# A change to a kernel

A Trainium2 kernel in raw Bass for eight cores. Each change is traced through the code before it is run; then its result is given, and at the end why.

## The inputs

From the reference program:

~~~python
D_MODEL = 1024
BATCH = 1
SEQ = 2048
DEPTH = 1
CHUNK = 64
CONV_WIDTH = 3
D_CONV = D_MODEL
CONV_GROUPS = 16
HEAD_DIM = 64
N_Q_HEADS = 16
N_KV_HEADS = 2
GQA_GROUP = N_Q_HEADS // N_KV_HEADS
D_ATTN = N_Q_HEADS * HEAD_DIM
D_KV = N_KV_HEADS * HEAD_DIM
WINDOW = 128
WINDOW_CHUNKS = WINDOW // CHUNK
RMS_EPS = 1e-6
NEG_INF = -1e30
SPLIT_SIZES = (D_CONV, D_CONV, D_CONV, D_CONV,
               D_ATTN, D_KV, D_KV, D_ATTN,
               D_MODEL, D_MODEL)
SPLIT_POINTS = tuple(int(v) for v in np.cumsum(SPLIT_SIZES)[:-1])
D_IN_PROJ = int(sum(SPLIT_SIZES))
kernel_name = "hybrid_shortconv_swa_sink_gated_merge"
_drawn_inputs = setup_inputs
def setup_inputs(seed: int = 0) -> dict:
    key = jax.random.key(seed)
    ks = jax.random.split(key, 10)
    x = jax.random.normal(ks[0], (BATCH, SEQ, D_MODEL), jnp.float32)
    norm_pre = 1.0 + 0.05 * jax.random.normal(ks[1], (DEPTH, D_MODEL), jnp.float32)
    w_in = jax.random.normal(ks[2], (DEPTH, D_MODEL, D_IN_PROJ), jnp.float32) * D_MODEL ** -0.5
    conv_w = jax.random.normal(ks[3], (DEPTH, CONV_WIDTH, D_CONV), jnp.float32) * CONV_WIDTH ** -0.5
    sinks = 0.5 * jax.random.normal(ks[4], (DEPTH, N_Q_HEADS), jnp.float32)
    w_proj_a = jax.random.normal(ks[5], (DEPTH, D_CONV, D_MODEL), jnp.float32) * D_CONV ** -0.5
    w_proj_b = jax.random.normal(ks[6], (DEPTH, D_ATTN, D_MODEL), jnp.float32) * D_ATTN ** -0.5
    w_out = jax.random.normal(ks[7], (DEPTH, D_MODEL, D_MODEL), jnp.float32) * D_MODEL ** -0.5
    norm_post = 1.0 + 0.05 * jax.random.normal(ks[8], (DEPTH, D_MODEL), jnp.float32)
    return {"x": x, "norm_pre": norm_pre, "w_in": w_in, "conv_w": conv_w, "sinks": sinks,
            "w_proj_a": w_proj_a, "w_proj_b": w_proj_b, "w_out": w_out, "norm_post": norm_post}
def setup_inputs(seed=0):
    import zlib
    import numpy as np
    out = dict(_drawn_inputs(seed))
    spreads = {}
    factors = {'sinks': 8.0}
    for name, (base, spread) in spreads.items():
        noise = np.random.default_rng([zlib.crc32(name.encode()), seed]).standard_normal(out[name].shape)
        drawn = base * np.exp(spread * noise) if base else spread * noise
        out[name] = __import__('jax').numpy.asarray(drawn.astype(out[name].dtype))
    for name, factor in factors.items():
        out[name] = (out[name] * factor).astype(out[name].dtype)
    return out
~~~

## The kernel

This version passes the check below. Parts that the changes do not touch are left out, as marked.

~~~python
from contextlib import ExitStack
import numpy as np
import concourse.bass as bass
from concourse import mybir
CORES = 8
P = 128
D = 1024
KT = D // P
SEQ = 2048
T = SEQ // CORES
NT = T // P
CHUNK = 64
NC = T // CHUNK
HALO = CHUNK
TH = HALO + T
HD = 64
NH = 16
GROUPS = 2
PAIRS = NH // 2
CW = 3
TC = T + CW - 1
SCALE = HD ** -0.5
EPS = 1e-6
NEG = -1e30
WIDE = 512
# ... lines 26 to 35 stand in the diff
    + [(kind, 0) for kind in ("q", "zb", "xa", "c", "za", "b")]
    + [(kind, 1) for kind in ("xa", "c", "za", "b", "q", "zb")]
    + [(kind, c) for c in range(NWIDE) for kind in ("ga", "pa")]
    + [(kind, c) for c in range(NWIDE) for kind in ("gb", "pb")]
)
TOKEN_MAJOR = ("ga", "pa", "gb", "pb")
JOBS, FIRST_JOB, PIECES = [], [], []
for chunk, (kind, at) in enumerate(CHUNKS):
# ... lines 44 to 51 stand in the diff
    else:
        JOBS += [(kind, at * 4 + n, first, n) for n in range(4)]
        PIECES += [chunk] * 4
FIRST_JOB.append(len(JOBS))
JOB = {(kind, tile): j for j, (kind, tile, _, _) in enumerate(JOBS)}
OUT_PIECE = len(PIECES)
# ... lines 58 to 77 stand in the diff
    ((2, 3, 4, 5, 6, 8, 9), (5, 6, 7, 8, 8, 10, 11), (8, 9, 10, 11, 11, 12, 13), (10, 11, 12, 13, 13, 14, 15))]
VALUE_STEPS = [tuple(PAIR_STEPS[s][-1] + n for n in (2, 4, 5)) for s in (1, 3)] + [
    (PAIR_STEPS[5][-1] + 1, PAIR_STEPS[5][-1] + 2, PAIR_STEPS[5][-1] + 3),
    (PAIR_STEPS[7][-1], PAIR_STEPS[7][-1] + 1, PAIR_STEPS[7][-1] + 2)]
SCORES_AFTER, MAX_AT, EXP_AT, SUM_AT, PROBS_AT, TURN_AFTER, TURNED_AT = (
# ... lines 83 to 102 stand in the diff
    ACT, ALU, AX = mybir.ActivationFunctionType, mybir.AluOpType, mybir.AxisListType
    def dram(name, shape, kind="ExternalInput"):
# ... lines 105 to 111 stand in the diff
    out = dram("out", [NT, P, D], kind="ExternalOutput")
    ctx = ExitStack()
    def sb(name, shape, dt=f32):
        return ctx.enter_context(nc.sbuf_tensor(name, shape, dt))
    def sem(name):
        return ctx.enter_context(nc.semaphore(name))
    w_raw = sb("w_raw", [P, RAW, PIECE])
    w_hi, w_lo = sb("w_hi", [P, RING, PIECE], f32r), sb("w_lo", [P, RING, PIECE], f32r)
    h_hi, h_lo = sb("h_hi", [P, KT, TH], f32r), sb("h_lo", [P, KT, TH], f32r)
    ua_hi, ua_lo = sb("ua_hi", [P, KT, T], f32r), sb("ua_lo", [P, KT, T], f32r)
    m_hi, m_lo = ua_hi, ua_lo
    ub_hi, ub_lo = sb("ub_hi", [P, KT, T], f32r), sb("ub_lo", [P, KT, T], f32r)
    queries = sb("queries", [P, 4, NC, P], f32r)
    keys = sb("keys", [P, GROUPS, 2, TH], f32r)
    v_hi, v_lo = sb("v_hi", [P, NC, P], f32r), sb("v_lo", [P, NC, P], f32r)
# ... lines 127 to 137 stand in the diff
    merged = stage[:, 0:NT * D].rearrange("p (t d) -> p t d", t=NT)
# ... lines 139 to 144 stand in the diff
    gpre = consts[:, 0:KT]
    taps = consts[:, KT:KT + CW * KT].rearrange("p (w k) -> p w k", w=CW)
# ... lines 147 to 171 stand in the diff
    bank_free = [sem(f"bank_free{n}") for n in range(8)]
    khi_ready, klo_ready, vT_done, vhi_ready, vlo_ready = map(
        sem, ("khi_ready", "klo_ready", "vT_done", "vhi_ready", "vlo_ready"))
    qhi_ready, tanh_ready, gate_ready = map(sem, ("qhi_ready", "tanh_ready", "gate_ready"))
    tap2_done, tap1_done, conv_done, gated_ready, tanh_normed = map(
        sem, ("tap2_done", "tap1_done", "conv_done", "gated_ready", "tanh_normed"))
    uahi_ready, ualo_ready = sem("uahi_ready"), sem("ualo_ready")
    scores_done, masked, max_ready, top_ready, negm_ready, exp_done = map(
        sem, ("scores_done", "masked", "max_ready", "top_ready", "negm_ready", "exp_done"))
    den_ready, rden_ready, probs_ready, pT_done, pthi_ready, ptlo_ready = map(
        sem, ("den_ready", "rden_ready", "probs_ready", "pT_done", "pthi_ready", "ptlo_ready"))
    values_done, attended, ubhi_ready, ublo_ready = map(sem, ("values_done", "attended", "ubhi_ready", "ublo_ready"))
    msum_ready, mT_done, mhi_ready, mlo_ready = map(sem, ("msum_ready", "mT_done", "mhi_ready", "mlo_ready"))
    rows_done, osq_done, oms_added, ors_ready, y_ready, res_added = map(
        sem, ("rows_done", "osq_done", "oms_added", "ors_ready", "y_ready", "res_added"))
    stored = sem("stored")
    def out_bank(t, begin, end):
        if (t, begin, end) == OUT_PARTS[-1]:
            return bank[:, SCORE_BANK, 0:end - begin]
        c = begin // WIDE
        return bank[:, OUT_BANK[t][c], begin - c * WIDE:end - c * WIDE]
    def f(ap):
        return ap.bitcast(f32)
    halves = (slice(0, PIECE // 2), slice(PIECE // 2, PIECE))
# ... lines 196 to 201 stand in the diff
    def frees(j):
        return bank_free[RELEASE[j][0]]
    def twice(ap):
        return ap.unsqueeze(1).to_broadcast([P, 2, ap.shape[1]])
    def piece_tile(ring, first, k, columns, wide=WIDE):
        per = PIECE // wide
        at = k % per * wide
        return ring[:, (first + k // per) % RING, at + columns.start:at + columns.stop]
    OUT_PARTS = [(0, 0, WIDE), (0, WIDE, D), (1, 0, WIDE), (1, WIDE, WIDE + WIDE // 2), (1, WIDE + WIDE // 2, D)]
    STORED_PARTS = [(t, begin, begin + WIDE) for t in range(NT) for begin in range(0, D, WIDE)]
    OUT_BANK = ((VALUE_BANK, VALUE_BANK + 1), (JOB_BANK[-4], JOB_BANK[-3]))
    values_bank = bank[:, VALUE_BANK:VALUE_BANK + 2, :].rearrange("p b (c g n) -> p (b c) g n", g=GROUPS, n=P)
    scores_bank = bank[:, SCORE_BANK, :].rearrange("p (c n) -> p c n", n=P)
    ctx.enter_context(nc.allow_non_contiguous_dma(reason="small constants, once"))
# ... lines 216 to 223 stand in the diff
                sp.dma_start(w_raw[:, p % RAW, :], pieces[p]).then_inc(raw_loaded[p % RAW], 16)
            for n, (begin, end) in enumerate(X_PARTS):
# ... lines 226 to 243 stand in the diff
                sp.dma_start(out[t][:, begin:end], x_rows[:, t, begin:end]).then_inc(stored, 16)
# ... lines 245 to 281 stand in the diff
                        pe.wait_ge(wlo_ready, first + k // 2 + 1)
                    mm = three(job_bank(j), [u[:, k, at + t * P:at + (t + 1) * P] for u in halves],
                               [piece_tile(w, first, k, slice(0, WIDE)) for w in (w_hi, w_lo)], k == 0, k == KT - 1)
                mm.then_inc(job_done, 1)
            def values_turned():
                pe.wait_ge(*drained(JOB["v", 0]))
                for c in range(NC):
                    mm = nc.tensor.transpose(bank[:, TURN_BANK, c * P:(c + 1) * P],
                                             v_turned[:, c * CHUNK:(c + 2) * CHUNK], ident[:, :])
                mm.then_inc(vT_done, 1)
            def scores(s):
# ... lines 293 to 298 left out
                for c in range(NC):
                    for part in range(2):
                        mm = nc.tensor.matmul(scores_bank[:, c, :], queries[:, s % 4, c, :],
# ... lines 302 to 304 left out
            def probs_turned(s):
# ... lines 306 to 310 left out
                for c in range(NC):
                    mm = nc.tensor.transpose(bank[:, TURN_BANK, c * P:(c + 1) * P], probs[:, s % 2, c, :], ident[:, :])
                mm.then_inc(pT_done, 1)
            def values(i):
                pe.wait_ge(ptlo_ready, 2 * i + 2)
# ... lines 316 to 323 stand in the diff
                mm.then_inc(values_done, 1)
            def merged_turned(c, t):
                n = c * NT + t
                pe.wait_ge(msum_ready, n + 1)
                if n >= 2:
                    pe.wait_ge(mlo_ready, n - 1)
                for k in range(4):
                    at = c * WIDE + k * P
# ... lines 332 to 337 stand in the diff
                    mm = nc.tensor.matmul(bank[:, SCORE_BANK, begin:end], x_rstd[:, n:n + 1].to_broadcast([P, P]),
                                          ident[:, 0:end - begin], start=True, stop=True)
                pe.wait_ge(twin_ready, 1)
                for n in range(2):
                    mm = nc.tensor.matmul(bank[:, SCORE_BANK, TH + n:TH + NC:2], twin[:, n, :], x_rstd[:, 0:NT],
                                          start=True, stop=True)
                mm.then_inc(rstd_spread, 1)
            pe.wait_ge(ident_ready, 1)
            for _ in range(WARM):
# ... lines 347 to 359 stand in the diff
                    channel_job(j, slice(TH - TC, TH))
                elif kind in CHANNEL_MAJOR:
                    channel_job(j, slice(HALO, TH))
                elif kind in ("ga", "gb"):
                    token_job(j, first, n, (h_hi, h_lo), HALO)
                elif kind == "pa":
                    pe.wait_ge(ualo_ready, KT // 2)
# ... lines 367 to 382 left out
            def out_part(t, begin, end, half):
                c = begin // WIDE
                for k in range(half * 4, half * 4 + 4):
# ... lines 386 to 388 left out
                    at = k % 2 * WIDE - c * WIDE
                    cols = slice(at + begin, at + end)
                    mm = three(out_bank(t, begin, end), [m[:, k, t * P:(t + 1) * P] for m in (m_hi, m_lo)],
# ... lines 392 to 394 left out
            for j in (len(JOBS) - 4, len(JOBS) - 3):
                pe.wait_ge(*drained(j))
# ... lines 397 to 401 left out
            for t, begin, end in OUT_PARTS:
                if end - begin < WIDE:
                    out_part(t, begin, end, 0)
                out_part(t, begin, end, 1).then_inc(rows_done, 1)
# ... lines 406 to 420 stand in the diff
            def exponentials(s):
                act.wait_ge(negm_ready, s + 1)
                if s >= 2:
                    act.wait_ge(pT_done, s - 1)
                for c in range(NC):
                    A.activation(probs[:, s % 2, c, :], scores_bank[:, c, :], ACT.Exp, bias=negm[:, c:c + 1],
                                 scale=q_scale[:, c:c + 1], accum_out=esum[:, c:c + 1])
                A.activation(esink[:, :], negm[:, :], ACT.Exp, bias=sink[:, s:s + 1]).then_inc(exp_done, 1)
            def probabilities(s):
                act.wait_ge(rden_ready, s + 1)
                for c in range(NC):
                    i_ = A.activation(probs[:, s % 2, c, :], probs[:, s % 2, c, :], ACT.Copy, scale=rden[:, c:c + 1])
                i_.then_inc(probs_ready, 1)
            def probs_hi(s):
# ... lines 435 to 437 left out
                A.activation(pt_hi[:, s % 2, :, :].rearrange("p c n -> p (c n)"), bank[:, TURN_BANK, :],
                             ACT.Copy).then_inc(pthi_ready, 1)
            def ub_high(i):
                act.wait_ge(attended, i + 1)
                A.activation(ub_hi[:, 2 * i:2 * i + 2, :], gate_b[:, 2 * i:2 * i + 2, :], ACT.Copy,
                             scale=0.5).then_inc(ubhi_ready, 1)
            def merged_hi(c, t):
                n = c * NT + t
                act.wait_ge(mT_done, n + 1)
# ... lines 447 to 459 stand in the diff
                A.activation(half_rstd[:, :], x_rstd[:, :], ACT.Copy, scale=0.5)
                A.activation(rstd2[:, :], bank[:, SCORE_BANK, 0:TH], ACT.Square).then_inc(rstd2_ready, 1)
            def act_part(j, kind, tile):
                if DRAINED_WITH[j] != j:
                    return
                if kind == "k":
                    act.wait_ge(*drained(j))
                    for g in range(GROUPS):
                        for half in range(2):
                            i_ = A.activation(keys[half * HD:(half + 1) * HD, g, 0, :], k_normed[g * HD:(g + 1) * HD, :],
# ... lines 470 to 486 left out
                elif kind in ("ga", "gb"):
                    c, t = tile
                    act.wait_ge(job_done, j + 1)
                    if (kind, c) == ("ga", 0):
                        act.wait_ge(gated_ready, KT // 2)
                        act.wait_ge(gate_ready, KT)
                    else:
                        before, at = {("ga", 1): ("pa", 0), ("gb", 0): ("pa", 1), ("gb", 1): ("pb", 0)}[kind, c]
                        act.wait_ge(*drained(JOB[before, (at, t)]))
                    A.activation(tanh_wide[:, t, :], job_bank(j), ACT.Tanh, scale=half_rstd[:, t:t + 1]).then_inc(frees(j), 1)
                    if kind == "ga":
                        act.wait_ge(*drained(j))
# ... lines 499 to 516 stand in the diff
                    probs_hi(TURNED_AT[j])
                if j in UB_AT:
                    ub_high(UB_AT[j])
                if j == TURN_V_AFTER + 1:
                    act.wait_ge(vT_done, 1)
                    A.activation(v_hi[:, :, :].rearrange("p c n -> p (c n)"), bank[:, TURN_BANK, :],
                                 ACT.Copy).then_inc(vhi_ready, 1)
                before, at_before = JOBS[j - 1][0:2]
                if before == "c" and at_before % 2 == 1:
                    act.wait_ge(*drained(j - 1))
                    if at_before >= 4:
                        act.wait_ge(ualo_ready, (at_before - 4) // 2 + 1)
                    for i in (at_before - 1, at_before):
                        A.activation(conv[:, i % 4, :], cx[:, i % 4, CW - 1:], ACT.Copy,
                                     scale=taps[:, CW - 1, i:i + 1]).then_inc(tap2_done, 1)
# ... lines 532 to 555 left out
            for n, (t, begin, end) in enumerate(OUT_PARTS):
                act.wait_ge(rows_done, n + 1)
                A.activation(merged[:, t, begin:end], out_bank(t, begin, end), ACT.Square, scale=D ** -0.5,
                             accum_out=out_sq[:, n:n + 1]).then_inc(osq_done, 1)
# ... lines 560 to 574 stand in the diff
            def maxima(s, step):
                if step == 0:
                    dve.wait_ge(scores_done, s + 1)
                    V.tensor_scalar(scores_bank[:, 0, 0:CHUNK], scores_bank[:, 0, 0:CHUNK], halo_mask, None,
                                    ALU.add).then_inc(masked, 1)
                elif step == 1:
                    dve.wait_ge(masked, s + 1)
                    V.tensor_reduce(mx[:, :], scores_bank, AX.X, ALU.max).then_inc(max_ready, 1)
                elif step == 2:
                    dve.wait_ge(max_ready, s + 1)
                    V.tensor_tensor(top[:, :], mx[:, :], q_nscale[:, :], ALU.mult).then_inc(top_ready, 1)
# ... lines 586 to 599 left out
            def attend(i):
                dve.wait_ge(values_done, i + 1)
                dve.wait_ge(gate_ready, GATES.index(("zb", 2 * i + 1)) + 1)
                for g in range(GROUPS):
# ... lines 604 to 606 left out
                    i_ = V.tensor_tensor(gate, got, gate, ALU.mult)
# ... lines 608 to 612 left out
            def convolve(last):
# ... lines 614 to 617 left out
                for i in (last - 1, last):
                    dve.wait_ge(tap1_done, i + 1)
                    V.scalar_tensor_tensor(conv[:, i % 4, :], cx[:, i % 4, 0:T], taps[:, 0, i:i + 1], conv[:, i % 4, :],
                                           ALU.mult, ALU.add).then_inc(conv_done, 1)
            def ua_low(i):
                dve.wait_ge(uahi_ready, i // 2 + 1)
                V.scalar_tensor_tensor(ua_lo[:, i - 1:i + 1, :], conv[:, i % 4 - 1:i % 4 + 1, :], 0.5,
                                       f(ua_hi[:, i - 1:i + 1, :]), ALU.mult, ALU.subtract).then_inc(ualo_ready, 1)
            def merged_lo(c, t):
                n = c * NT + t
                dve.wait_ge(mhi_ready, n + 1)
                V.scalar_tensor_tensor(m_lo[:, c * 4:c * 4 + 4, t * P:(t + 1) * P],
                                       bank[:, SCORE_BANK + n % 2, :].rearrange("p (k n) -> p k n", n=P), 0.5,
                                       f(m_hi[:, c * 4:c * 4 + 4, t * P:(t + 1) * P]), ALU.mult,
# ... lines 632 to 638 stand in the diff
                n = JOBS[j][3]
                pair = slice(n - 1, n + 1)
                dve.wait_ge(job_done, j + 1)
                if kind == "v":
                    dve.wait_ge(rstd_ready, 1)
                    V.tensor_tensor(v_turned[:, :], job_bank(j)[:, 0:TH], rstd[:, :], ALU.mult).then_inc(frees(j), 1)
                elif kind == "k":
                    V.tensor_tensor(k_normed[:, :], job_bank(j)[:, 0:TH], rstd[:, :], ALU.mult).then_inc(frees(j), 1)
# ... lines 647 to 662 left out
                else:
                    c, t = tile
                    cols = slice(c * WIDE, (c + 1) * WIDE)
# ... lines 666 to 676 left out
            def second_part(j, kind, tile):
                if DRAINED_WITH[j] != j:
                    return
                if kind == "k":
                    dve.wait_ge(khi_ready, 1)
                    for g in range(GROUPS):
                        r = slice(g * HD, (g + 1) * HD)
                        for half in range(2):
                            i_ = V.tensor_tensor(keys[half * HD:(half + 1) * HD, g, 1, :], k_normed[r, :],
                                                 f(keys[r, g, 0, :]), ALU.subtract)
                    i_.then_inc(klo_ready, 1)
                elif kind == "q":
                    q = pair_banks(j, T).rearrange("p b (c n) -> p b c n", n=CHUNK)
                    for a in range(2):
                        r, cols = slice(a * HD, (a + 1) * HD), slice(a * CHUNK, (a + 1) * CHUNK)
                        pair = slice(tile % 4 - 1, tile % 4 + 1)
                        dve.wait_ge(qhi_ready, tile // 2 * 2 + a + 1)
                        i_ = V.tensor_tensor(queries[(1 - a) * HD:(2 - a) * HD, pair, :, cols], q[r],
# ... lines 695 to 702 left out
            def third_part(j, kind, tile):
# ... lines 704 to 708 left out
                V.tensor_tensor(conv[:, pair, :], conv[:, pair, :], gates[:, 2:4, :], ALU.mult).then_inc(gated_ready, 1)
            dve.wait_ge(consts_loaded, 16)
            V.tensor_scalar(nsink[:, :], sink, -1.0, None, ALU.mult).then_inc(nsink_ready, 1)
            dve.wait_ge(nsink_ready, 1)
            for k in range(KT):
# ... lines 714 to 721 stand in the diff
                if j in MAX_AT:
                    maxima(MAX_AT[j], 0)
                if j in SUM_AT:
                    sums(SUM_AT[j], 0)
                before = SPLIT_BESIDE.get(j - 1, [])
# ... lines 727 to 771 left out
            for n, (t, begin, end) in enumerate(OUT_PARTS):
                first = [part[0] for part in OUT_PARTS].index(t)
                last = n + 1 == len(OUT_PARTS) or OUT_PARTS[n + 1][0] != t
                dve.wait_ge(osq_done, n + 1)
                if n == first + 1:
                    V.tensor_scalar(out_ms[:, t:t + 1], out_sq[:, first:n], out_sq[:, n:n + 1], EPS, ALU.add,
                                    ALU.add).then_inc(oms_added, 1)
                elif n > first:
                    dve.wait_ge(oms_added, n - t - 1)
# ... lines 781 to 786 stand in the diff
                        if t_ == t:
                            V.scalar_tensor_tensor(x_rows[:, t, begin:end], y[:, t, begin:end], out_rstd[:, t:t + 1],
                                                   x_rows[:, t, begin:end], ALU.mult, ALU.add).then_inc(res_added, 1)
# ... lines 790 to 797 stand in the diff
                            pattern=[[-1, P]], channel_multiplier=1).then_inc(ident_ready, 1)
            pool.wait_ge(ident_ready, 1)
# ... lines 800 to 805 stand in the diff
                pool.wait_ge(oms_added, sum(part[0] <= t for part in OUT_PARTS) - t - 1)
                G.tensor_tensor(out_rstd[:, t:t + 1], out_ms[:, t:t + 1], mhalf[:, 0:1], ALU.pow).then_inc(ors_ready, 1)
    return nc
def lay_out(inputs):
    a = {name: np.asarray(value, dtype=np.float32) for name, value in inputs.items()}
# ... lines 811 to 819 left out
    def cut(w):
        per = PIECE // w.shape[1]
# ... lines 822 to 831 stand in the diff
    pieces = np.ascontiguousarray(np.stack(laid))
    def by_partition(vector):
        return vector.reshape(-1, P).T
    heads = a["sinks"][0].reshape(GROUPS, PAIRS // 2, 2).transpose(1, 0, 2).reshape(PAIRS, 2)
    vectors = [by_partition(a["norm_pre"][0])] + [by_partition(a["conv_w"][0, w]) for w in range(CW)]
    vectors.append(np.repeat(heads.T, CHUNK, axis=0))
    x = a["x"].reshape(SEQ, D)
    padded = np.concatenate([np.zeros((HALO, D), np.float32), x])
    maps = []
    for core in range(CORES):
        mask = np.full((P, 1), NEG if core == 0 else 0.0, np.float32)
# ... lines 843 to 849 stand in the diff
            "norm_post": np.ascontiguousarray(a["norm_post"]),
        })
# ... lines 852 to 858 left out
~~~

## The check

Each version is built for the chip and then run in the instruction-level simulator with its race detector on. The run must end, and the outputs must be finite and agree with the reference within bounds. A version can fail by a data race, a semaphore race, a deadlock, NaN or inf, wrong values, a read of memory that it has not written, or a refusal by the build. The simulator fills memory that was never written with NaN and refuses most reads of bytes that still belong to an earlier tile. The race detector takes semaphore waits and drains, with what follows from them, as order. Queue order serves between TensorE's matmuls and transposes, except in the row-tile case below; on another engine it does not order a compute instruction's write after an earlier compute instruction's read, whatever the distance. It also counts as data races, when nothing orders them, two engines on one PSUM bank and 32-partition quadrant, reads included; two matmuls from different row tiles of one tiling mode into one bank and quadrant; and two Pool instructions in which different Q7 cores both read or both write the same 16 partitions, the cores being counted from each operand's start partition. A wait on an engine's compute instruction covers its earlier compute instructions. Most reads of SBUF or PSUM bytes last written under another tensor's name are refused, padding included.

## Change 1, to the kernel above

~~~diff
--- before.py
+++ after.py
@@ -26,10 +26,10 @@
 NWIDE = D // WIDE
 PIECE = 1024
 RAW, RING = 5, 8
-HALVED = 3
+KV_COLS, KV_STEPS = 4 * GROUPS * HD, KT // 2
 X_PARTS = [(0, 1), (1, 2)] + [(k, k + 2) for k in range(2, KT, 2)]
-ROWS_BEFORE = 5
-WARM = 10
+ROWS_BEFORE = 24
+WARM = 8
 CHANNEL_MAJOR = ("q", "zb", "xa", "c", "za", "b")
 CHUNKS = (
     [("kv", 0)]
@@ -44,8 +44,7 @@
     first = len(PIECES)
     FIRST_JOB.append(len(JOBS))
     if kind == "kv":
-        JOBS += [("v", 0, first, 0), ("k", 0, first, 1)]
-        PIECES += [chunk] * 2
+        JOBS += [("v", 0, None, 0), ("k", 0, None, 1)]
     elif kind in TOKEN_MAJOR:
         JOBS += [(kind, (at, t), first, t) for t in range(NT)]
         PIECES += [chunk] * 4
@@ -58,20 +57,21 @@
 PIECES += [len(CHUNKS)] * 4 + [len(CHUNKS) + 1] * 4
 NPIECES = len(PIECES)
 BLOCKS = [(HALO + t * P, HALO + (t + 1) * P) for t in range(NT)] + [(0, HALO)]
+SUMMED = [(HALO + t * P, HALO + (t + 1) * P) for t in range(NT)] + [(0, P)]
 JOB_BANKS = 4
 SCORE_BANK, TURN_BANK, VALUE_BANK = 4, 5, 6
-EARLY_BANKS = (0, 1, 2, 3, VALUE_BANK, VALUE_BANK + 1)
-EARLY = len(EARLY_BANKS)
-JOB_BANK = [EARLY_BANKS[j] if j < EARLY else (j - EARLY) % JOB_BANKS for j in range(len(JOBS))]
+EARLY = 6
+EARLY_BANKS = (0, 1, 2, 2, 3, 3, VALUE_BANK, VALUE_BANK + 1)
+SHARED = range(2, EARLY)
+JOB_BANK = [EARLY_BANKS[j] if j < len(EARLY_BANKS) else (j - len(EARLY_BANKS)) % JOB_BANKS for j in range(len(JOBS))]
 DRAINED_WITH = [j + (kind in CHANNEL_MAJOR and n % 2 == 0) for j, (kind, _, _, n) in enumerate(JOBS)]
 RELEASE = [(JOB_BANK[last], sum(DRAINED_WITH[i] == i and JOB_BANK[i] == JOB_BANK[last] for i in range(last + 1)))
            for last in DRAINED_WITH]
-SIDE_BY_SIDE = {jobs[0]: jobs for jobs in (range(0, FIRST_JOB[1]), range(FIRST_JOB[1], EARLY), range(EARLY, EARLY + 2))}
+SIDE_BY_SIDE = {jobs[0]: jobs for jobs in (range(0, EARLY), range(EARLY, EARLY + 2))}
 NORM_JOB = 2
 DRAINED_BESIDE = {0: [], 1: [], NORM_JOB: [0, 1], NORM_JOB + 1: [2, 3]}
 DRAINED_BESIDE.update((j, [j]) for j in range(NORM_JOB + 2, len(JOBS)))
-SPLIT_BESIDE = {**DRAINED_BESIDE, NORM_JOB: [], NORM_JOB + 1: [3, 1], 5: [], 11: [11, 5]}
-NORM_AFTER = 5
+SPLIT_BESIDE = {**DRAINED_BESIDE, NORM_JOB: [], NORM_JOB + 1: [3, 1], 5: [], 7: [7, 5]}
 TURN_V_AFTER = EARLY
 PAIR_STEPS = [tuple(j + n for n in (0, 1, 2, 3, 4, 6, 7)) for j in (10, 19, 28, 35)] + [
     tuple(JOB["q", 4] + n for n in steps) for steps in
@@ -83,20 +83,24 @@
     {j: s for s, j in enumerate(step)} for step in zip(*PAIR_STEPS))
 VALUES_AFTER, ATTENDED_AT, UB_AT = ({j: i for i, j in enumerate(step)} for step in zip(*VALUE_STEPS))
 GATES = [(kind, tile) for kind, tile, _, n in JOBS if kind in ("za", "zb") and n % 2 == 1]
-FIRST_COUNTS = {1: (3, 1), 2: (1, 3, 0, 0)}
+FIRST_CHUNK = 2
+HI_FIRST = {0: (0, 2), 1: (2, 4)}
+LO_FIRST = {0: (0, 1), 1: (1, 4)}
 HI_COUNTS = {4: (1, 2, 1, 0), 2: (2, 2)}
 LO_COUNTS = {4: (0, 2, 1, 1), 2: (1, 3)}
-def splits(counts, ahead):
-    beside = {j: [] for j in range(-1, len(JOBS))}
-    for chunk in range(1, len(CHUNKS) + 1):
+def splits(counts, ahead, first):
+    beside = {j: [] for j in range(len(JOBS))}
+    for j, (begin, end) in first.items():
+        beside[j] += [p for p in range(NPIECES) if PIECES[p] == FIRST_CHUNK][begin:end]
+    for chunk in range(FIRST_CHUNK + 1, len(CHUNKS) + 1):
         pieces = [p for p in range(NPIECES) if PIECES[p] == chunk]
         jobs = range(FIRST_JOB[chunk - 1], FIRST_JOB[chunk])
-        for j, n in zip(jobs, FIRST_COUNTS.get(chunk, counts[len(jobs)])):
-            beside[j - ahead * (chunk in FIRST_COUNTS)] += pieces[:n]
+        for j, n in zip(jobs, counts[len(jobs)]):
+            beside[j - ahead] += pieces[:n]
             pieces = pieces[n:]
     return beside
-HI_BESIDE = splits(HI_COUNTS, 1)
-LO_BESIDE = splits(LO_COUNTS, 0)
+HI_BESIDE = splits(HI_COUNTS, 1, HI_FIRST)
+LO_BESIDE = splits(LO_COUNTS, 0, LO_FIRST)
 def build_program():
     nc = bass.Bass("TRN2", target_bir_lowering=False)
     f32, f32r = mybir.dt.float32, mybir.dt.float32r
@@ -105,7 +109,7 @@
         return nc.dram_tensor(name, shape, f32, kind=kind).ap()
     x_turned = dram("x_turned", [KT // 2, P, 2, TH])
     x_own = dram("x_own", [NT, P, D])
-    x_halo = dram("x_halo", [HALO, D])
+    kv_pieces = dram("kv_pieces", [KV_STEPS, P, KV_COLS])
     pieces = dram("pieces", [NPIECES, P, PIECE])
     small = dram("small", [P, KT + CW * KT + PAIRS + 1])
     norm_post = dram("norm_post", [1, D])
@@ -127,11 +131,12 @@
     probs = sb("probs", [P, 2, NC, P])
     pt_hi, pt_lo = sb("pt_hi", [P, GROUPS, NC, P], f32r), sb("pt_lo", [P, GROUPS, NC, P], f32r)
     gate_b = sb("gate_b", [P, KT, T])
+    kv_raw, kv_hi, kv_lo = (t[:, :, :].rearrange("p k n -> p (k n)").rearrange("p (s n) -> p s n", s=KV_STEPS)
+                            for t in (gate_b, ub_hi, ub_lo))
     y = gate_b[:, :, :].rearrange("p k n -> p (k n)").rearrange("p (t d) -> p t d", t=NT)
-    stage = sb("stage", [P, KT * TH + D])
+    stage = sb("stage", [P, max(8 * TC + 4 * T, NT * (D + WIDE))])
     xt = stage[:, 0:KT * TH].rearrange("p (k n) -> p k n", k=KT)
     v_turned, k_normed = stage[:, 0:TH], stage[:, TH:2 * TH]
-    halo_rows = stage[0:HALO, KT * TH:]
     xa_s = stage[:, 0:4 * TC].rearrange("p (k n) -> p k n", k=4)
     cx = stage[:, 4 * TC:8 * TC].rearrange("p (k n) -> p k n", k=4)
     conv = stage[:, 8 * TC:8 * TC + 4 * T].rearrange("p (k n) -> p k n", k=4)
@@ -139,6 +144,7 @@
     part_b = stage[:, NT * D:NT * (D + WIDE)].rearrange("p (t n) -> p t n", t=NT)
     gates = sb("gates", [P, 4, T])
     tanh_wide = gates[:, :, :].rearrange("p k n -> p (k n)").rearrange("p (t n) -> p t n", t=NT)
+    square, square_sum = (gates[:, :, :].rearrange("p k n -> p (k n)")[:, n * TH:(n + 1) * TH] for n in range(2))
     x_rows = sb("x_rows", [P, NT, D])
     gpost = sb("gpost", [P, D])
     consts = sb("consts", [P, KT + CW * KT + PAIRS + 1])
@@ -147,25 +153,27 @@
     sink = consts[:, KT + CW * KT:KT + CW * KT + PAIRS]
     halo_mask = consts[:, KT + CW * KT + PAIRS:]
     nsink = sb("nsink", [P, PAIRS])
-    mhalf = sb("mhalf", [P, len(BLOCKS)])
-    x_sq, x_ms, x_rstd, half_rstd = (sb(n, [P, len(BLOCKS)]) for n in ("x_sq", "x_ms", "x_rstd", "half_rstd"))
+    mhalf, shares = sb("mhalf", [P, len(BLOCKS)]), sb("shares", [P, 2])
+    x_ms, x_rstd, half_rstd = (sb(n, [P, len(BLOCKS)]) for n in ("x_ms", "x_rstd", "half_rstd"))
     rstd, rstd2 = sb("rstd", [P, TH]), sb("rstd2", [P, TH])
     q_scale, q_nscale, top = (sb(n, [P, NC]) for n in ("q_scale", "q_nscale", "top"))
-    ident = sb("ident", [P, P])
+    ident, primed = sb("ident", [P, P]), sb("primed", [P, len(BLOCKS)])
     twin = sb("twin", [P, 2, P])
     mx, negm, esum, esink, den, rden = (sb(n, [P, NC]) for n in ("mx", "negm", "esum", "esink", "den", "rden"))
     out_sq = sb("out_sq", [P, NT * NWIDE + 1])
     out_ms, out_rstd = sb("out_ms", [P, NT]), sb("out_rstd", [P, NT])
     bank = ctx.enter_context(nc.psum_tensor("bank", [P, 8, WIDE], f32))
     raw_loaded = [sem(f"raw_loaded{n}") for n in range(RAW)]
-    half_loaded = [sem(f"half_loaded{n}") for n in range(2 * HALVED)]
+    kv_loaded = [sem(f"kv_loaded{n}") for n in range(KV_STEPS)]
+    kvhi_ready, kvlo_ready = sem("kvhi_ready"), sem("kvlo_ready")
+    half_loaded = [sem(f"half_loaded{n}") for n in range(2)]
     half_hi_ready, half_lo_ready = sem("half_hi_ready"), sem("half_lo_ready")
     x_loaded = [sem(f"x_loaded{n}") for n in range(len(X_PARTS))]
-    rows_loaded = [sem(f"rows_loaded{n}") for n in range(len(BLOCKS))]
+    rows_loaded = [sem(f"rows_loaded{n}") for n in range(NT)]
     consts_loaded, gpost_loaded = map(sem, ("consts_loaded", "gpost_loaded"))
     pool_set, ident_ready, twin_ready, nsink_ready = map(sem, ("pool_set", "ident_ready", "twin_ready", "nsink_ready"))
-    xsq_done, xms_ready, xrs_ready, rstd_spread, rstd_ready, rstd2_ready = map(
-        sem, ("xsq_done", "xms_ready", "xrs_ready", "rstd_spread", "rstd_ready", "rstd2_ready"))
+    squared, summed, xsq_done, xms_ready, xrs_ready, rstd_spread, rstd_ready, rstd2_ready = map(
+        sem, ("squared", "summed", "xsq_done", "xms_ready", "xrs_ready", "rstd_spread", "rstd_ready", "rstd2_ready"))
     hhi_ready, hlo_ready = map(sem, ("hhi_ready", "hlo_ready"))
     whi_ready, wlo_ready = sem("whi_ready"), sem("wlo_ready")
     job_done = sem("job_done")
@@ -196,6 +204,8 @@
     def job_bank(j):
         return bank[:, JOB_BANK[j], :]
     def pair_banks(j, n):
+        if j in SHARED:
+            return bank[:, JOB_BANK[j], :].rearrange("p (b n) -> p b n", b=2)
         return bank[:, JOB_BANK[j] - 1:JOB_BANK[j] + 1, 0:n]
     def drained(j):
         return bank_free[RELEASE[j][0]], RELEASE[j][1]
@@ -216,8 +226,10 @@
     with ctx, nc.Block() as block:
         @block.sync
         def _(sp):
-            def load_half(p, h):
-                sp.dma_start(w_raw[:, p, halves[h]], pieces[p][:, halves[h]]).then_inc(half_loaded[2 * p + h], 16)
+            def load_half(h):
+                sp.dma_start(w_raw[:, 0, halves[h]], pieces[0][:, halves[h]]).then_inc(half_loaded[h], 16)
+            def load_kv(step):
+                sp.dma_start(kv_raw[:, step, :], kv_pieces[step]).then_inc(kv_loaded[step], 16)
             def load(p):
                 if p >= RAW:
                     sp.wait_ge(wlo_ready, p - RAW + 1)
@@ -226,18 +238,18 @@
                 tiles = slice(begin % 2, begin % 2 + end - begin)
                 sp.dma_start(xt[:, begin:end, :], x_turned[begin // 2][:, tiles, :]).then_inc(x_loaded[n], 16)
                 if begin % 2 == 0:
-                    load_half(begin // 4, begin // 2 % 2)
-            for p in range(2, HALVED):
-                load_half(p, 0)
-                load_half(p, 1)
-            for p in range(HALVED, ROWS_BEFORE):
+                    load_kv(begin // 2)
+                if begin < 2:
+                    load_half(begin)
+                else:
+                    load(begin // 2)
+            for p in range(KV_STEPS, ROWS_BEFORE):
                 load(p)
             for t in range(NT):
                 sp.dma_start(x_rows[:, t, :], x_own[t]).then_inc(rows_loaded[t], 16)
-            sp.dma_start(halo_rows, x_halo).then_inc(rows_loaded[NT], 16)
             for p in range(ROWS_BEFORE, NPIECES):
                 load(p)
-                if p == 2 * RING:
+                if p == ROWS_BEFORE:
                     sp.dma_start(gpost[:, :], norm_post.to_broadcast([P, D])).then_inc(gpost_loaded, 16)
             for n, (t, begin, end) in enumerate(STORED_PARTS):
                 sp.wait_ge(res_added, n + 1)
@@ -245,37 +257,81 @@
             sp.wait_ge(stored, 16 * len(STORED_PARTS))
         @block.tensor
         def _(pe):
-            def three(dst, stationary, moving, first, last):
+            def three(dst, stationary, moving, first, last, shared=False):
                 (s_hi, s_lo), (v_hi_, v_lo_) = stationary, moving
                 for n, (s, v) in enumerate(((s_hi, v_hi_), (s_hi, v_lo_), (s_lo, v_hi_))):
-                    mm = nc.tensor.matmul(dst, s, v, start=first and n == 0, stop=last and n == 2)
+                    mm = nc.tensor.matmul(dst, s, v, start=first and n == 0, stop=last and n == 2,
+                                          skip_group_check=shared)
                 return mm
-            def channel_tile(j, k, tokens, wide=WIDE):
+            def job_columns(j):
+                n = JOBS[j][3]
+                at = n % 2 * T if j in SHARED else 0
+                return job_bank(j)[:, at:at + T]
+            def channel_tile(j, k, tokens):
                 first, n = JOBS[j][2:]
-                per = PIECE // wide
-                p = first + k // per
-                if n == 0 and k % per == 0:
-                    pe.wait_ge(half_lo_ready if p < HALVED else wlo_ready, p + 1)
-                if n == 0 and p < HALVED and k % per == per // 2:
-                    pe.wait_ge(wlo_ready, p + 1)
-                if j == 0:
-                    pe.wait_ge(hlo_ready, k + 1)
+                if n == 0 and k % 2 == 0:
+                    pe.wait_ge(wlo_ready, first + k // 2 + 1)
                 cols = slice(n * P, (n + 1) * P)
-                return three(job_bank(j)[:, 0:tokens.stop - tokens.start],
-                             [piece_tile(w, first, k, cols, wide) for w in (w_hi, w_lo)],
+                return three(job_bank(j)[:, 0:tokens.stop - tokens.start], [piece_tile(w, first, k, cols) for w in (w_hi, w_lo)],
                              [h[:, k, tokens] for h in (h_hi, h_lo)], k == 0, k == KT - 1)
             def channel_job(j, tokens):
                 for k in range(KT):
                     mm = channel_tile(j, k, tokens)
                 mm.then_inc(job_done, 1)
-            def channel_jobs(jobs, tokens, wide=WIDE):
+            def channel_jobs(jobs, tokens):
                 for k in range(KT):
                     for j in jobs:
-                        mm = channel_tile(j, k, tokens, wide)
+                        mm = channel_tile(j, k, tokens)
                         if k == KT - 1:
                             mm.then_inc(job_done, 1)
-                    if NORM_JOB in jobs and k == NORM_AFTER:
-                        norm_spread()
+            def kv_tile(n, k):
+                at = k % 2 * 2 * GROUPS * HD + n * P
+                return [w[:, k // 2, at:at + P] for w in (kv_hi, kv_lo)], [h[:, k, :] for h in (h_hi, h_lo)]
+            def kv_first():
+                (v_w, v_h), (k_w, k_h) = kv_tile(0, 0), kv_tile(1, 0)
+                dst = [job_bank(j)[:, 0:TH] for j in range(2)]
+                pe.wait_ge(hhi_ready, 1)
+                pe.wait_ge(kvhi_ready, 1)
+                nc.tensor.matmul(dst[0], v_w[0], v_h[0], start=True, stop=False)
+                nc.tensor.matmul(dst[1], k_w[0], k_h[0], start=True, stop=False)
+                pe.wait_ge(hlo_ready, 1)
+                nc.tensor.matmul(dst[0], v_w[0], v_h[1], start=False, stop=False)
+                nc.tensor.matmul(dst[1], k_w[0], k_h[1], start=False, stop=False)
+                pe.wait_ge(kvlo_ready, 1)
+                nc.tensor.matmul(dst[0], v_w[1], v_h[0], start=False, stop=False)
+                nc.tensor.matmul(dst[1], k_w[1], k_h[0], start=False, stop=False)
+            def kv_step(k):
+                pe.wait_ge(hlo_ready, k + 1)
+                if k % 2 == 0:
+                    pe.wait_ge(kvlo_ready, k // 2 + 1)
+                for n in range(2):
+                    mm = three(job_bank(n)[:, 0:TH], *kv_tile(n, k), False, k == KT - 1)
+                    if k == KT - 1:
+                        mm.then_inc(job_done, 1)
+            def q_step(k):
+                if k == 0:
+                    pe.wait_ge(half_lo_ready, 1)
+                elif k == 1 or k % 2 == 0:
+                    pe.wait_ge(wlo_ready, k // 2 + 1)
+                for j in range(2, EARLY):
+                    first, n = JOBS[j][2:]
+                    cols = slice(n * P, (n + 1) * P)
+                    w_parts, h_parts = [piece_tile(w, first, k, cols) for w in (w_hi, w_lo)], [h[:, k, HALO:] for h in (h_hi, h_lo)]
+                    mm = three(job_columns(j), w_parts, h_parts, k == 0 and n % 2 == 0, k == KT - 1, shared=True)
+                    if k == KT - 1:
+                        mm.then_inc(job_done, 1)
+            def early_jobs():
+                kv_first()
+                q_step(0)
+                kv_step(1)
+                q_step(1)
+                for k in range(2, KT, 2):
+                    kv_step(k)
+                    kv_step(k + 1)
+                    if k == KT - 2:
+                        row_means()
+                    q_step(k)
+                    q_step(k + 1)
             def token_job(j, first, t, halves, at):
                 for k in range(KT):
                     if t == 0 and k % 2 == 0:
@@ -316,8 +372,7 @@
                 if i:
                     pe.wait_ge(attended, i)
                 else:
-                    for j in range(JOB_BANKS, EARLY):
-                        pe.wait_ge(*drained(j))
+                    pe.wait_ge(*drained(EARLY + 1))
                 for c in range(NC):
                     mm = three(values_bank[:, c, :, :], [v[:, c, :] for v in (v_hi, v_lo)],
                                [pt[:, :, c, :] for pt in (pt_hi, pt_lo)], True, True)
@@ -332,6 +387,12 @@
                     mm = nc.tensor.transpose(bank[:, SCORE_BANK + n % 2, k * P:(k + 1) * P],
                                              merged[:, t, at:at + P], ident[:, :])
                 mm.then_inc(mT_done, 1)
+            def row_means():
+                pe.wait_ge(summed, KT - 1)
+                for n, (begin, end) in enumerate(SUMMED):
+                    at = TH + NC + 2 * n
+                    mm = nc.tensor.matmul(bank[:, SCORE_BANK, at:at + 2], square_sum[:, begin:end], shares[:, :], start=True, stop=True)
+                mm.then_inc(xsq_done, 1)
             def norm_spread():
                 pe.wait_ge(xrs_ready, 1)
                 for n, (begin, end) in enumerate(BLOCKS):
@@ -347,13 +408,13 @@
                 nc.tensor.matmul(bank[:, TURN_BANK, 0:P], ident[:, :], ident[:, :], start=True, stop=True)
             for j, (kind, tile, first, n) in enumerate(JOBS):
                 for i in SIDE_BY_SIDE.get(j, [j]):
-                    if JOB_BANK[i] in JOB_BANK[:i]:
+                    if j >= EARLY and JOB_BANK[i] in JOB_BANK[:i]:
                         pe.wait_ge(*drained(max(o for o in range(i) if JOB_BANK[o] == JOB_BANK[i])))
-                if j in SIDE_BY_SIDE:
-                    if kind == "v":
-                        channel_jobs(SIDE_BY_SIDE[j], slice(0, TH), 2 * P)
-                    else:
-                        channel_jobs(SIDE_BY_SIDE[j], slice(HALO, TH))
+                if j == 0:
+                    early_jobs()
+                    norm_spread()
+                elif j in SIDE_BY_SIDE:
+                    channel_jobs(SIDE_BY_SIDE[j], slice(HALO, TH))
                 elif j < EARLY + 2:
                     pass
                 elif kind in ("xa", "c"):
@@ -406,15 +467,14 @@
         @block.scalar
         def _(act):
             A = nc.scalar
-            def split_half_hi(p, h):
-                act.wait_ge(half_loaded[2 * p + h], 16)
-                A.activation(w_hi[:, p, halves[h]], w_raw[:, p, halves[h]], ACT.Copy).then_inc((half_hi_ready, whi_ready)[h], 1)
+            def split_half_hi(h):
+                act.wait_ge(half_loaded[h], 16)
+                A.activation(w_hi[:, 0, halves[h]], w_raw[:, 0, halves[h]], ACT.Copy).then_inc((half_hi_ready, whi_ready)[h], 1)
+            def split_kv_hi(step):
+                act.wait_ge(kv_loaded[step], 16)
+                A.activation(kv_hi[:, step, :], kv_raw[:, step, :], ACT.Copy).then_inc(kvhi_ready, 1)
             def split_hi(p):
-                if p < HALVED:
-                    split_half_hi(p, 0)
-                    split_half_hi(p, 1)
-                    return
-                act.wait_ge(raw_loaded[p % RAW], 16 * (p // RAW + (p % RAW >= HALVED)))
+                act.wait_ge(raw_loaded[p % RAW], 16 * (p // RAW + (p % RAW > 0)))
                 if p >= RING:
                     act.wait_ge(job_done, FIRST_JOB[PIECES[p - RING] + 1])
                 A.activation(w_hi[:, p % RING, :], w_raw[:, p % RAW, :], ACT.Copy).then_inc(whi_ready, 1)
@@ -447,13 +507,6 @@
                 A.activation(m_hi[:, c * 4:c * 4 + 4, t * P:(t + 1) * P],
                              bank[:, SCORE_BANK + n % 2, :].rearrange("p (k n) -> p k n", n=P), ACT.Copy,
                              scale=0.5).then_inc(mhi_ready, 1)
-            def x_norm():
-                for n, rows in enumerate([x_rows[:, t, :] for t in range(NT)] + [halo_rows]):
-                    act.wait_ge(rows_loaded[n], 16)
-                    squared = y[:, n, :] if n < NT else halo_rows
-                    i_ = A.activation(squared, rows, ACT.Square, scale=D ** -0.5,
-                                      accum_out=x_sq[0:rows.shape[0], n:n + 1])
-                i_.then_inc(xsq_done, 1)
             def norm_forms():
                 A.activation(q_scale[:, :], bank[:, SCORE_BANK, TH:TH + NC], ACT.Copy, scale=SCALE)
                 A.activation(q_nscale[:, :], bank[:, SCORE_BANK, TH:TH + NC], ACT.Copy, scale=-SCALE)
@@ -499,18 +552,20 @@
                         A.activation(tanh_wide[:, t, :], tanh_wide[:, t, :], ACT.Copy,
                                      scale=x_rstd[:, t:t + 1]).then_inc(tanh_normed, 1)
             act.dma_start(consts[:, :], small).then_inc(consts_loaded, 16)
+            act.wait_ge(pool_set, 1)
+            A.activation(primed[:, :], mhalf[:, :], ACT.Copy)
             act.wait_ge(consts_loaded, 16)
             for k in range(KT):
                 act.wait_ge(x_loaded[max(n for n, (begin, _) in enumerate(X_PARTS) if begin <= k)], 16)
                 A.activation(h_hi[:, k, :], xt[:, k, :], ACT.Copy, scale=gpre[:, k:k + 1]).then_inc(hhi_ready, 1)
-                if k % 2 == 0:
-                    split_half_hi(k // 4, k // 2 % 2)
-            for p in HI_BESIDE[-1]:
-                split_hi(p)
-            act.wait_ge(pool_set, 3)
+                if k == 0:
+                    split_kv_hi(0)
+                if k < 2:
+                    split_half_hi(k)
+                elif k % 2 == 1:
+                    split_kv_hi(k // 2)
+                    split_hi(k // 2)
             for j, (kind, tile, first, n) in enumerate(JOBS):
-                if j == NORM_JOB - 2:
-                    x_norm()
                 if j in EXP_AT:
                     exponentials(EXP_AT[j])
                 if j in TURNED_AT:
@@ -560,15 +615,14 @@
         @block.vector
         def _(dve):
             V = nc.vector
-            def split_half_lo(p, h):
-                dve.wait_ge((half_hi_ready, whi_ready)[h], p + 1)
-                V.tensor_tensor(w_lo[:, p, halves[h]], w_raw[:, p, halves[h]], f(w_hi[:, p, halves[h]]),
+            def split_half_lo(h):
+                dve.wait_ge((half_hi_ready, whi_ready)[h], 1)
+                V.tensor_tensor(w_lo[:, 0, halves[h]], w_raw[:, 0, halves[h]], f(w_hi[:, 0, halves[h]]),
                                 ALU.subtract).then_inc((half_lo_ready, wlo_ready)[h], 1)
+            def split_kv_lo(step):
+                dve.wait_ge(kvhi_ready, step + 1)
+                V.tensor_tensor(kv_lo[:, step, :], kv_raw[:, step, :], f(kv_hi[:, step, :]), ALU.subtract).then_inc(kvlo_ready, 1)
             def split_lo(p):
-                if p < HALVED:
-                    split_half_lo(p, 0)
-                    split_half_lo(p, 1)
-                    return
                 dve.wait_ge(whi_ready, p + 1)
                 V.tensor_tensor(w_lo[:, p % RING, :], w_raw[:, p % RAW, :], f(w_hi[:, p % RING, :]),
                                 ALU.subtract).then_inc(wlo_ready, 1)
@@ -632,7 +686,8 @@
                                        ALU.subtract).then_inc(mlo_ready, 1)
             def x_mean():
                 dve.wait_ge(xsq_done, 1)
-                V.tensor_scalar(x_ms[:, :], x_sq[:, :], EPS, None, ALU.add).then_inc(xms_ready, 1)
+                means = bank[:, SCORE_BANK, TH + NC:TH + NC + 2 * len(SUMMED):2]
+                V.tensor_scalar(x_ms[:, :], means, EPS, None, ALU.add).then_inc(xms_ready, 1)
             def first_part(j, kind, tile):
                 if kind in ("q", "ga", "gb") or DRAINED_WITH[j] != j:
                     return
@@ -714,8 +769,13 @@
                 dve.wait_ge(hhi_ready, k + 1)
                 V.scalar_tensor_tensor(h_lo[:, k, :], xt[:, k, :], gpre[:, k:k + 1], f(h_hi[:, k, :]), ALU.mult,
                                        ALU.subtract).then_inc(hlo_ready, 1)
-                if k % 2 == 0:
-                    split_half_lo(k // 4, k // 2 % 2)
+                if k == 0:
+                    split_kv_lo(0)
+                if k < 2:
+                    split_half_lo(k)
+                elif k % 2 == 1:
+                    split_kv_lo(k // 2)
+                    split_lo(k // 2)
             for j, (kind, tile, first, n) in enumerate(JOBS):
                 if j == NORM_JOB - 1:
                     x_mean()
@@ -781,6 +841,7 @@
                     V.tensor_tensor(out_ms[:, t:t + 1], out_ms[:, t:t + 1], out_sq[:, n:n + 1], ALU.add).then_inc(oms_added, 1)
                 V.tensor_tensor(y[:, t, begin:end], out_bank(t, begin, end), gpost[:, begin:end], ALU.mult).then_inc(y_ready, 1)
                 if last:
+                    dve.wait_ge(rows_loaded[t], 16)
                     dve.wait_ge(ors_ready, t + 1)
                     dve.wait_ge(y_ready, n + 1)
                     for t_, begin, end in STORED_PARTS:
@@ -790,8 +851,8 @@
         @block.gpsimd
         def _(pool):
             G = nc.gpsimd
-            G.memset(x_sq[:, :], 0.0).then_inc(pool_set, 1)
             G.memset(mhalf[:, :], -0.5).then_inc(pool_set, 1)
+            G.memset(shares[:, :], 1.0 / D).then_inc(pool_set, 1)
             G.memset(ident[:, :], 0.0).then_inc(pool_set, 1)
             pool.wait_ge(pool_set, 3)
             G.affine_select(out=ident[:, :], in_=ident[:, :], compare_op=ALU.not_equal, fill=1.0, base=0,
@@ -800,6 +861,16 @@
             G.tensor_copy(twin[:, :, :].rearrange("p r (a n) -> p r a n", a=2),
                           ident[:, :].rearrange("p (r n) -> p r n", r=2).unsqueeze(2).to_broadcast([P, 2, 2, CHUNK])
                           ).then_inc(twin_ready, 1)
+            for k in range(KT):
+                pool.wait_ge(x_loaded[max(n for n, (begin, _) in enumerate(X_PARTS) if begin <= k)], 16)
+                if k == 0:
+                    G.tensor_tensor(square_sum, xt[:, 0, :], xt[:, 0, :], ALU.mult).then_inc(squared, 1)
+                    continue
+                if k > 1:
+                    pool.wait_ge(summed, k - 1)
+                G.tensor_tensor(square, xt[:, k, :], xt[:, k, :], ALU.mult).then_inc(squared, 1)
+                pool.wait_ge(squared, k + 1)
+                G.tensor_tensor(square_sum, square_sum, square, ALU.add).then_inc(summed, 1)
             pool.wait_ge(xms_ready, 1)
             G.tensor_tensor(x_rstd[:, :], x_ms[:, :], mhalf[:, :], ALU.pow).then_inc(xrs_ready, 1)
             for t in range(NT):
@@ -822,10 +893,10 @@
         return list(w.reshape(-1, per, P, w.shape[1]).transpose(0, 2, 1, 3).reshape(-1, P, PIECE))
     laid = []
     for kind, at in CHUNKS:
-        if kind == "kv":
-            laid += cut(np.concatenate([v, k], axis=1))
-        else:
+        if kind != "kv":
             laid += cut(by_kind[kind][:, at * WIDE:(at + 1) * WIDE])
+    vk = np.concatenate([v, k], axis=1)
+    kv_pieces = np.ascontiguousarray(vk.reshape(KV_STEPS, 2, P, 2 * GROUPS * HD).transpose(0, 2, 1, 3).reshape(KV_STEPS, P, KV_COLS))
     for half in range(2):
         for at in range(NWIDE):
             laid += cut(by_kind["out"][half * WIDE:(half + 1) * WIDE, at * WIDE:(at + 1) * WIDE])
@@ -843,7 +914,7 @@
         own = padded[core * T:core * T + TH].T.reshape(KT // 2, 2, P, TH).transpose(0, 2, 1, 3)
         maps.append({
             "x_turned": np.ascontiguousarray(own),
-            "x_halo": np.ascontiguousarray(padded[core * T:core * T + HALO]),
+            "kv_pieces": kv_pieces,
             "x_own": np.ascontiguousarray(x[core * T:(core + 1) * T].reshape(NT, P, D)),
             "pieces": pieces,
             "small": np.ascontiguousarray(np.concatenate(vectors + [mask], axis=1)),
~~~

### Trace

1. Hunks, in order.
 - Constants: `KV_COLS`=512, `KV_STEPS`=4, `ROWS_BEFORE`=24, `WARM`=8. The `kv` chunk takes no ring pieces.
 - Bank map: `EARLY_BANKS` = (0,1,2,2,3,3,6,7), `SHARED` = jobs 2..5, new `SIDE_BY_SIDE`, `SPLIT_BESIDE`, `SUMMED`.
 - `splits` gets explicit first entries.
 - DRAM: `kv_pieces` in, `x_halo` out.
 - SBUF: `kv_raw/kv_hi/kv_lo` over `gate_b/ub_hi/ub_lo`; `square`, `square_sum` over `gates`; `stage` resized; `shares`, `primed` added; `x_sq` gone.
 - Semaphores: `kv_loaded`, `kvhi_ready`, `kvlo_ready`, `squared`, `summed`; smaller `half_loaded`, `rows_loaded`.
 - `pair_banks`, SP loads, PE `kv_first/kv_step/q_step/early_jobs/row_means`.
 - ACT and DVE preambles, `x_mean`, late `rows_loaded` wait, Pool sum of squares, host layout.

2. Sizes. `gate_b` holds 8*256 = 2048 elements and the kv views need 4*512 = 2048. `gates` holds 1024 and the two squares need 640. `stage` is max(2064+1024, 3072) = 3088, covering `xt` at 2560, `conv` to 3088 and `part_b` to 3072. It was 3584, so space shrinks. `SUMMED` has three blocks; their means end at column 324+6 = 330 of 512.

3. Piece numbering. `PIECES` is 20 chunks of 4 (chunk numbers 1..20), plus 8: 88 pieces, `OUT_PIECE`=80. `laid` skips kv, giving 80+8. `FIRST_JOB` = 0,2,6,10,... Pieces 0..3 are q, 4..7 zb. `HI_BESIDE[0]`=[4,5], `[1]`=[6,7]; `LO_BESIDE[0]`=[4], `[1]`=[5,6,7]. Chunk 3 (pieces 8..11) goes beside 5,6,7 on ACT and 7,8,9 on DVE. Each piece is split once, in rising order.

4. Raw slots. SP issues halves of piece 0, then `load(begin // 2)` for 1,2,3, then 4 upward. `raw_loaded[p % RAW], 16 * (p // RAW + (p % RAW > 0))`: p=1 gives 16, p=5 gives 16 (slot 0's first full load), p=6 gives 32. Does load(5) overwrite half 0 early? It waits `wlo_ready` 1, from `split_half_lo(1)`, and that wait covers the earlier `split_half_lo(0)`, which itself waited for ACT. Closed.

5. Ring slots. `split_hi(8)` waits `job_done` ≥ FIRST_JOB[2] = 6, all q readers. p=12 waits FIRST_JOB[3]=10. p=84 waits FIRST_JOB[21]=66, the last job. The waits match slot readers.

6. Preamble counts. ACT k=0: h, kv 0, half 0; k=1: h, half 1; k=3,5,7: h, kv k//2, piece k//2. DVE mirrors it. PE `kv_first` waits hhi 1, kvhi 1, hlo 1, kvlo 1 before the matching operand. `q_step(0)` waits half_lo 1; k=1 waits wlo 1; k=2,4,6 wait 2,3,4. `kv_step(k)` waits hlo k+1 and kvlo k//2+1; `kv_step(7)` uses kvlo 4 from k=6. All producers are in the preamble, so no cycle forms.

7. kv layout. The host reshapes to (4,2,128,256) and transposes, so tile k sits in step k//2 at k%2*256, v first, then k. `at = k % 2 * 2 * GROUPS * HD + n * P` matches. For k=0 all three products occur in `kv_first`, with one start per bank; the rest pass `False`.

8. Shared banks. Jobs 2 and 3 write bank 2 columns 0:256 and 256:512. Does job 3 accumulate on stale data without a start? `k == 0 and n % 2 == 0` starts only job 2. The Trainium skill's PSUM page states that this clears the bits across the 2 KiB bank on the written quadrants, all four here, so job 3's first matmul overwrites disjoint columns and later ones add. Job 2 never starts again. This is the page's first idiom. `skip_group_check` is passed on all of these.

9. Draining shared banks. `pair_banks(3, T)` is bank 2 as [P,2,256]. Its release is bank 2 count 1, and job 5's is bank 3 count 1. PE finishes job 3 before the final job 4 and 5 products, which go to bank 3, so a reader of bank 2 after `job_done` 4 meets no PE write there. Job 10 waits job 3's release, job 11 waits job 5's, whose second part follows `7: [7, 5]`, before anything needing job 11. ACT and DVE on q work on different 64-partition halves behind `qhi_ready`.

10. Other banks. Jobs 6,7 use 6,7, released as bank 7 count 1; `values(0)` waits `drained(EARLY + 1)`. Jobs 8,9 wait for v and k. Job 12 waits for 8 (released with 9). Out parts use `JOB_BANK[-4]`, `[-3]` = 2,3 (jobs 62,63, both waited on), while jobs 64,65 use 0,1. Pairs stay on (0,1) or (2,3).

11. Pool sums. k=0 writes `square_sum`; k=1 writes `square`, waits squared 2, adds (summed 1). k=2 waits summed 1 before rewriting `square`. k=7 waits summed 6 and ends at 7, which `row_means` awaits. All accesses start at partition 0, so cores keep their partitions, and every cross-instruction reuse has a wait.

12. `row_means`: stationary `square_sum[:, begin:end]` (128 columns), moving `shares` [P,2] of 1/1024, fp32, output 128 by 2. This sums over channels. `shares` is ordered through pool_set 3, then ident_ready. Later starts in bank 4 clear bits, not data. Block 2 covers tokens 0..127; rows 64..127 are finite and meet zeros of `ident[:, 0:64]`. Values are right.

13. Bank 4 ordering: PE writes, xsq_done, DVE reads one PSUM tensor, xms_ready, Pool, xrs_ready, PE `norm_spread`. DVE reaches `x_mean` at j=1 with only splits before it; pieces 4..7 load on wlo ≤ 3. PE waits xrs only after the early jobs. No deadlock.

14. Does a write of `v_turned` (stage 0:320) race Pool's reads of `xt`? DVE waits `rstd_ready`, and the spread behind it waits `xrs_ready`, issued after all Pool reads and waits. Norm-form call lines are omitted. The k write follows on DVE. ACT and DVE reads of `xt` precede `job_done`.

15. Does zb data overwrite `gate_b` while kv is read? The drain waits `job_done` ≥ 8; PE had waited kvlo 4, so DVE and ACT reads of `kv_raw` are finished. `ub_high` waits `attended`, far after PE's kv reads. `gates` is reused after later jobs, covering `row_means`. The views keep the tensors' own names.

16. Removed waits. ACT's `pool_set` 3 guarded `x_sq`, now gone; `primed` reads `mhalf`, written by the first increment of that semaphore. The order of `x_rows` came through ACT; now `dve.wait_ge(rows_loaded[t], 16)` stands before the residual read. SP issues those rows after load(23), which needs wlo 19, reached mid-loop. `gpost` goes at p=24, inside range(24,88).

17. Weighing. No fault is met. The riskiest new access is job 3's and 5's first matmul without start in a shared bank, closed by the whole-bank clear of the even job's start and by disjoint columns. Next is the kv alias over `gate_b`, closed by the `job_done` wait. Residual doubt lies in left-out drain lines and the group check. The forecast is a pass.

Verdict before the run: it passes the check (chance of passing: 85 in 100).

### Result

The version passed the check. It also gave the right result on a Trainium2 chip.

## Why change 1 passed

A near version deadlocked:

~~~text
DeadlockException: Deadlock detected!
simulate(): machine quiescent with 5 timeline(s) still parked — deadlock:
  Core 0: PE waits for ACT, ACT waits for PE.
  Core 0: PE is stuck at I-250 (EventSemaphore, just after kernel.py:408): bank_free2 (Sem143) is 0 and must be >= 1. ACT I-2783 (Activation, kernel.py:549) would add 1, but comes 303 instructions after I-2480, where ACT is stuck; 4 more instructions would add to it.
  Core 0: ACT is stuck at I-2480 (EventSemaphore, just before kernel.py:597): rstd_spread (Sem133) is 0 and must be >= 1. PE I-425 (Matmult, kernel.py:403) would add 1, but comes 175 instructions after I-250, where PE is stuck.
[cut]
~~~

From that version to this one:

~~~diff
--- before.py
+++ after.py
@@ -409,5 +409,5 @@
             for j, (kind, tile, first, n) in enumerate(JOBS):
                 for i in SIDE_BY_SIDE.get(j, [j]):
-                    if JOB_BANK[i] in JOB_BANK[:i]:
+                    if j >= EARLY and JOB_BANK[i] in JOB_BANK[:i]:
                         pe.wait_ge(*drained(max(o for o in range(i) if JOB_BANK[o] == JOB_BANK[i])))
                 if j == 0:
~~~

The place where it could most easily have broken is the bank wait before `early_jobs()`. At j = 0, `SIDE_BY_SIDE[0]` is `range(0, 6)`, so the inner loop visits all six early jobs before any matmul of theirs is issued. `EARLY_BANKS` now gives jobs 2 and 3 bank 2, and jobs 4 and 5 bank 3. The bare test `JOB_BANK[i] in JOB_BANK[:i]` is therefore true at i = 3, and `drained(2)` is `bank_free2` at count 1. That release belongs to the pair's drain with job 3, which PE has not yet computed.

The near version had that bare test. Its message names PE at `bank_free2 (Sem143) is 0 and must be >= 1`, and ACT at `rstd_spread (Sem133)`, which PE posts only from `norm_spread()`, after the early jobs. ACT's increment of `bank_free2` comes later in its own stream, so the two engines wait on each other.

`j >= EARLY and` removes these waits. They protect nothing here: the two jobs of a bank use disjoint 256-column ranges, and the even job's start clears the bank's bits only once, which the zero-region rule on the Trainium skill's PSUM page allows. From job 8 on the waits remain: job 10 waits for job 3's release and job 11 for job 5's. The deciding rule, that a wait cannot precede the work feeding its own increment, comes from the code and message.

The trace in hindsight. The forecast was right, but the decisive line was missed. Step 8 justified sharing a bank without a drain between its two jobs. Steps 6 and 13 ruled out a cycle by following the preamble counts and `norm_spread`; neither tested the `j >= EARLY and` guard at j = 0, and step 1 does not list it. Step 9 on the q drain and step 14 on the norm-form calls rested partly on left-out lines. The pass settles the doubt in step 17 about those drains and the group check for this program; the chip gave the right result too.

To carry over. When jobs issued side by side come to share a PSUM bank, evaluate the bank-reuse wait for every job of the group at the point where it is issued, and check that no release it names depends on a job of that same group.
